# A change to a kernel

A Trainium2 kernel in raw Bass. Each change is traced through the code before it is run; then its result is given, and at the end why.

## The inputs

From the reference program:

~~~python
D_MODEL = 1024
BATCH = 1
SEQ = 512
DEPTH = 1
DEC_BATCH = 1
DEC_SEQ = 1024
PAST_LEN = 128
HEAD_DIM = 64
N_ATTN_HEADS = 8
ATTN_WIDTH = N_ATTN_HEADS * HEAD_DIM
ROT_DIM = HEAD_DIM // 4
ROPE_THETA = 500000.0
DILATED_PATTERNS = ((128, 1), (512, 4), (2048, 16))
N_SSM_HEADS = 8
SSM_HEAD_DIM = 64
SSM_WIDTH = N_SSM_HEADS * SSM_HEAD_DIM
SSM_GROUPS = 2
D_STATE = 128
CONV_K = 5
CHUNK = 128
CONV_CH = SSM_WIDTH + 2 * SSM_GROUPS * D_STATE
MIX_WIDTH = ATTN_WIDTH + SSM_WIDTH
IN_SIZES = (ATTN_WIDTH, ATTN_WIDTH, ATTN_WIDTH, SSM_WIDTH, SSM_WIDTH,
            SSM_GROUPS * D_STATE, SSM_GROUPS * D_STATE, N_SSM_HEADS, N_SSM_HEADS)
IN_WIDTH = 3 * ATTN_WIDTH + 2 * SSM_WIDTH + 2 * SSM_GROUPS * D_STATE + 2 * N_SSM_HEADS
N_EXPERTS = 16
CAPACITY_FACTOR = 2
D_FF_EXPERT = 2816
ALPHA = (2.0 * DEPTH) ** 0.25
BETA = (8.0 * DEPTH) ** -0.25
LN_EPS = 1e-5
RMS_EPS = 1e-5
kernel_name = 'hybrid_dilated_attn_ssd_ec_moe_encoder'
~~~

The reference program's inputs, by name, type and shape:

~~~text
x_prompt: float32 [1, 512, 1024]
x_sample: float32 [1, 1024, 1024]
w_in: float32 [1, 1024, 3088]
conv_w: float32 [1, 5, 1024]
conv_b: float32 [1, 1024]
dt_bias: float32 [1, 2, 8]
a_log: float32 [1, 2, 8]
d_skip: float32 [1, 8]
ssm_norm_w: float32 [1, 512]
w_out: float32 [1, 1024, 1024]
ln1_g: float32 [1, 1024]
ln1_b: float32 [1, 1024]
w_router: float32 [1, 1024, 16]
w_gate: float32 [1, 16, 1024, 2816]
w_up: float32 [1, 16, 1024, 2816]
w_down: float32 [1, 16, 2816, 1024]
ln2_g: float32 [1, 1024]
ln2_b: float32 [1, 1024]
~~~

## The kernel

This version passes the check below. Parts that the changes do not touch are left out, as marked.

~~~python
from contextlib import ExitStack
import numpy as np
import concourse.bass as bass
from concourse import mybir
F32 = mybir.dt.float32
F32R = mybir.dt.float32r
U32 = mybir.dt.uint32
ALU = mybir.AluOpType
ACT = mybir.ActivationFunctionType
P = 128
SEQS = (512, 1024)
TOK = sum(SEQS)
# ... lines 13 to 15 left out
D = 1024
KD = D // P
# ... lines 18 to 28 left out
EXPERTS = 16
CAPS = tuple(2 * s // EXPERTS for s in SEQS)
CAP = sum(CAPS)
# ... lines 32 to 43 left out
    def sb(self, name, shape, dt=F32):
        return self.ctx.enter_context(self.nc.sbuf_tensor(f"{self.tag}_{name}", shape, dt))
    def ps(self, name, shape, dt=F32):
        return self.ctx.enter_context(self.nc.psum_tensor(f"{self.tag}_{name}", shape, dt))
    def sem(self, name):
        sem = self.ctx.enter_context(self.nc.semaphore(f"{self.tag}_{name}"))
        self.numbers.append(sem.num)
        return sem
    def sems(self, name, n=2):
        return [self.sem(f"{name}{i}") for i in range(n)]
def stage_project(nc, dram, res):
# ... lines 55 to 71 left out
    with ExitStack() as ctx:
# ... lines 73 to 92 left out
        ident = m.sb("ident", [P, P])
# ... lines 94 to 143 left out
        def _(pe):
# ... lines 145 to 178 left out
            def turn(j):
# ... lines 180 to 184 left out
                for i in range(KD // 2):
                    mm = pe.transpose(ps[:, BANKS + j % 2, P * i:P * i + P],
                                      qk[j % 2][:, 2 * i:2 * i + 2, :].rearrange("p a e -> p (a e)"), ident[:])
# ... lines 188 to 201 left out
        def _(act):
            def x_part(g, k):
# ... lines 204 to 207 left out
                act.copy(xhi[:, k, 512 * g:512 * g + 512], xst[g % 2][:, k, :]).then_inc(x_hi, 1)
            def w_part(n, k):
# ... lines 210 to 218 left out
                act.copy(whi[:, k, 0:width(n)], wraw[:, k, 0:width(n)]).then_inc(w_hi, 1)
            def evict(c, g):
# ... lines 221 to 225 left out
                act.copy(raw[c % 2][:, STARTS[g]:STARTS[g] + 512], ps[:, group_xb(c, g) % BANKS, :]).then_inc(evicted, 1)
# ... lines 227 to 231 left out
            def rows(n, t, half=0):
# ... lines 233 to 235 left out
                if n in QK:
# ... lines 237 to 242 left out
                    else:
                        act.copy(qk[j % 2], src).then_inc(evicted, 1)
                elif n == V:
                    if t >= 2:
                        act.wait_ge(rows_out[t % 2], 16 * NT + 16 * (t // 2))
                    act.copy(vt[t % 2], bank).then_inc(evicted, 1)
# ... lines 249 to 253 left out
            def turned(j):
# ... lines 255 to 258 left out
                act.copy(qkT[s], ps[:, BANKS + s, :].rearrange("p (i t) -> p i t", i=KD // 2)).then_inc(qkT_ready, 1)
# ... lines 260 to 354 left out
        def _(pool):
            pool.dma_start(cs[:], dram["rope"]).then_inc(const_in, 16)
            pool.dma_start(convw[:], dram["conv"]).then_inc(const_in, 16)
            pool.dma_start(ident[:], dram["ident"]).then_inc(const_in, 16)
# ... lines 359 to 387 left out
def stage_attend(nc, dram, res):
# ... lines 389 to 408 left out
    with ExitStack() as ctx:
# ... lines 410 to 419 left out
        ident = m.sb("ident", [P, P])
# ... lines 421 to 424 left out
        tr = [m.ps(f"tr{s}", [P, 4, P]) for s in range(2)]
# ... lines 426 to 456 left out
        def _(sp):
            sp.dma_start(band[:], dram["band"]).then_inc(const_in, 16)
            sp.dma_start(comb[:], dram["comb"]).then_inc(const_in, 16)
            sp.dma_start(ident[:], dram["ident"]).then_inc(const_in, 16)
# ... lines 461 to 527 left out
        def _(pe):
# ... lines 529 to 543 left out
            def transposes(h, j):
# ... lines 545 to 548 left out
                for i in range(2 + classes(j)[2]):
                    mm = pe.transpose(tr[b][:, i, :], probs[d][:, i // 2, P * (i % 2):P * (i % 2) + P], ident[:])
# ... lines 551 to 583 left out
        def _(dve):
# ... lines 585 to 598 left out
            def copy_even(h, j):
                n = ITEMS * h + j
                if j % 2 == 0:
# ... lines 602 to 604 left out
                    dve.tensor_copy(pT[0][:, 0:tiles, :], tr[0][:, 0:tiles, :]).then_inc(copied[0], 1)
# ... lines 606 to 632 left out
        def _(act):
# ... lines 634 to 645 left out
            def copy_odd(h, j):
                n = ITEMS * h + j
                if j % 2:
# ... lines 649 to 651 left out
                    act.copy(pT[1][:, 0:tiles, :], tr[1][:, 0:tiles, :]).then_inc(copied[1], 1)
# ... lines 653 to 662 left out
            act.copy(q2[0][:], raw[0][:, 0, :]).then_inc(split_done, 1)
            act.copy(k2[0][:, :, KR:KR + RUN], by_class(raw[0][:, 1, :])).then_inc(split_done, 1)
# ... lines 665 to 667 left out
def stage_ssd(nc, dram, res):
# ... lines 669 to 673 left out
    with ExitStack() as ctx:
        m = Mem(nc, ctx, "ssd")
        tri = m.sb("tri", [P, 5, P])
        ident = m.sb("ident", [P, P])
# ... lines 678 to 749 left out
        def _(sp):
            for dst, name in ((tri, "tri"), (ident, "ident"), (dtb, "dt_bias"), (alog, "a_log"), (dsk, "d_skip")):
                sp.dma_start(dst[:], dram[name]).then_inc(const_in, 16)
            src = dram["xbc"].rearrange("(c p) t -> p c t", p=P)
            with sp.Fori(0, NT // 2) as tt:
                for s in range(2):
                    t = 2 * tt + s
                    sp.wait_ge(off_mm, t + 1)
                    sp.dma_start(xb[s][:], src[:, :, bass.ds(t * P, P)]).then_inc(xb_in[s], 16)
# ... lines 759 to 761 left out
        def _(pe):
# ... lines 763 to 768 left out
            for n, (tr, off) in enumerate(sums):
                at = 512 * (n // 3) + NT * HEADS * (n % 3)
                mm = pe.matmul(flat[:, at:at + NT * HEADS], tri[:, tr, :], dtA[:, :, off:off + HEADS], start=True, stop=True)
            mm.then_inc(sums_mm, 1)
            pe.wait_ge(pre_exp, 4)
            def to_tokens(t, tt, s):
# ... lines 775 to 778 left out
                for j in range(SSM_W // P):
                    pe.transpose(psx[:, P * j:P * j + P], xb[s][:, j, :], ident[:])
                for g in range(GROUPS):
                    mm = pe.transpose(psb[:, 0, g, :], xb[s][:, SSM_W // P + g, :], ident[:])
# ... lines 783 to 830 left out
        def _(act):
# ... lines 832 to 842 left out
            def tokens(t, s):
# ... lines 844 to 847 left out
                act.copy(xtok[s][:].rearrange("p h e -> p (h e)"), psx[:]).then_inc(tok_ready, 1)
                act.copy(btok[s][:], psb[:, 0]).then_inc(tok_ready, 1)
            def scaled(t, s):
                act.wait_ge(y_mm, t + 1)
                for d in range(2):
                    for h in range(HEADS):
                        mul = act.mul(xdt[s][:, d, h, :], psx[:, HD * h:HD * h + HD], dt[:, bass.ds(t, 1), HEADS * d + h])
# ... lines 855 to 859 left out
            def body(t, tt, s, ahead):
# ... lines 861 to 865 left out
                act.copy(stb[:, bass.ds(t, 1), :, :].rearrange("p t h e -> p (t h) e"), pss[:]).then_inc(stb_ready, 1)
# ... lines 867 to 871 left out
        def _(pool):
# ... lines 873 to 876 left out
            def sources(t, s):
                pool.wait_ge(seg_mm, t + 1)
                a = dtA[:, bass.ds(t, 1), 0:HEADS].rearrange("p t h -> p (t h)").unsqueeze(2).broadcast_to([P, HEADS, P])
                pool.tensor_tensor(rf[s][:], a, tri[:, LE:LE + 1, :].broadcast_to([P, HEADS, P]), ALU.mult).then_inc(rf_ready, 1)
            def body(t, tt, s, ahead):
                pool.wait_ge(tok_ready, 2 + 2 * t + 1)
                pool.wait_ge(st_mm, t + 1)
                for d in range(2):
                    a = wdt[:, d, bass.ds(t, 1), :].rearrange("p t h -> p (t h)").unsqueeze(2).broadcast_to([P, HEADS, HD])
# ... lines 886 to 892 left out
        def _(dve):
# ... lines 894 to 927 left out
            def sources(t, s):
                dve.wait_ge(seg_mm, t + 1)
                dve.tensor_tensor(rb[s][:], over(dtA[:, bass.ds(t, 1), HEADS:], [P, HEADS, P]),
                                  tri[:, GE:GE + 1, :].broadcast_to([P, HEADS, P]), ALU.mult).then_inc(rb_ready, 1)
            def mask_cb(t, s):
                dve.wait_ge(cb_mm, t + 1)
                dve.wait_ge(w_ready, 2 * t + 2)
                for d, tr in ((0, LE), (1, GE)):
                    dve.tensor_tensor(cb[s][:, d], psb[:, 1], tri[:, tr:tr + 1, :].broadcast_to([P, GROUPS, P]),
                                      ALU.mult).then_inc(cb_ready, 1)
            def body(t, tt, s, ahead):
# ... lines 939 to 953 left out
                dve.tensor_tensor(yo[:], pso[:], over(ex[:, FROM_START, bass.ds(t, 1), :], [P, HEADS, HD]), ALU.mult).then_inc(y_step, 1)
                dve.wait_ge(sf_step, 2 + 2 * t)
                dve.tensor_tensor(Sf[:], Sf[:], over(ex[:, ALL_F, bass.ds(t, 1), :], [P, HEADS, HD]), ALU.mult).then_inc(sf_step, 1)
# ... lines 957 to 964 left out
                out = res["y"][:, bass.ds(t, 1), :].rearrange("p t (h e) -> p (t h) e", e=HD)
# ... lines 966 to 977 left out
def stage_mix(nc, dram, res):
# ... lines 979 to 990 left out
    with ExitStack() as ctx:
        m = Mem(nc, ctx, "mix")
        whi = m.sb("whi", [P, KD, D], F32R)
# ... lines 994 to 996 left out
        ln = m.sb("ln", [P, 2, D])
        ident = m.sb("ident", [P, P])
        half = m.sb("half", [P, 1])
        rows = [m.sb(f"rows{s}", [P, D]) for s in range(ROWS)]
        junk = m.sb("junk", [P, D])
# ... lines 1002 to 1023 left out
        tr = [m.ps(f"tr{b}", [P, 4, P]) for b in "AB"]
        hr = [m.ps(f"hr{b}", [P, 4, P]) for b in "AB"]
        po = m.ps("po", [P, D])
# ... lines 1027 to 1084 left out
        def _(sp):
# ... lines 1086 to 1120 left out
            sp.dma_start(ident[:], dram["ident"]).then_inc(ident_in, 16)
# ... lines 1122 to 1138 left out
        def _(pe):
# ... lines 1140 to 1152 left out
            def turn(i):
                if not 0 <= i < NT:
                    return
                for b, (of, done) in enumerate(((att[:, 0, tile(i), :], mix_att), (y[:, tile(i), :], mix_ssm))):
# ... lines 1157 to 1159 left out
                    for j in range(4):
                        mm = pe.transpose(tr[b][:, j, :], of[:, P * j:P * j + P], ident[:])
# ... lines 1162 to 1180 left out
            def turn_rows(i):
# ... lines 1182 to 1184 left out
                for b in range(2):
                    if i:
                        pe.wait_ge(ht_ready[b], i)
                    for j in range(4):
                        at = 512 * b + P * j
                        mm = pe.transpose(hr[b][:, j, :], rows[i % ROWS][:, at:at + P], ident[:])
# ... lines 1191 to 1210 left out
            for j in range(SPAN // P):
                mm = pe.transpose(tr[0][0:LISTS * LIST, j, :], wide[:, j, :], ident[:])
            mm.then_inc(at_mm, 1)
        @block.scalar
        def _(act):
            def high(i, b):
# ... lines 1217 to 1221 left out
                act.copy(mhi[b][:], tr[b][:]).then_inc(hi_ready[b], 1)
            def copy_rows(i):
# ... lines 1224 to 1227 left out
                for b in range(2):
                    act.wait_ge(ht_mm[b], i + 1)
                    act.copy(hT[:, 4 * b:4 * b + 4, :], hr[b][:]).then_inc(ht_ready[b], 1)
            def moments(i):
# ... lines 1232 to 1238 left out
                act.activation(junk[:], of, ACT.Identity, scale=-1.0 / D, accum_out=nmean[:, at]).then_inc(mean_ready, 1)
# ... lines 1240 to 1257 left out
            def weights(k):
                act.copy(whi[:, k, :], wlo[:, k, :].bitcast(F32)).then_inc(whi_ready, 1)
# ... lines 1260 to 1275 left out
        def _(pool):
# ... lines 1277 to 1294 left out
            for n in range(-4, NT):
# ... lines 1296 to 1299 left out
                if n >= 0:
                    pool.wait_ge(var_ready, n + 1)
                    root(n, rstd, var, rstd_tmp, rstd_ready, 1.0 / D, LN_EPS)
# ... lines 1303 to 1306 left out
        def _(dve):
# ... lines 1308 to 1329 left out
            def low(i, b):
# ... lines 1331 to 1333 left out
                dve.tensor_tensor(mlo[b][:], tr[b][:], mhi[b][:].bitcast(F32), ALU.subtract).then_inc(lo_ready[b], 1)
# ... lines 1335 to 1439 left out
            dve.tensor_copy(res["affT"][:], tr[0][0:LISTS * LIST].rearrange("e j t -> e (j t)")).then_inc(at_done, 1)
            dve.wait_ge(at_done, 1)
def stage_choose(nc, dram, res):
    HALF = CAPS[1]
    A, B, PR = 0, LIST, 2 * LIST
    with ExitStack() as ctx:
        m = Mem(nc, ctx, "top")
        ident = m.sb("ident", [P, P])
        val = m.sb("val", [LISTS * LIST, HALF])
        idx = m.sb("idx", [LISTS * LIST, HALF], U32)
        valb = m.sb("valb", [EXPERTS, HALF])
        valp = m.sb("valp", [EXPERTS, CAPS[0]])
        rowa = m.sb("rowa", [EXPERTS, HALF])
        rowb = m.sb("rowb", [EXPERTS, HALF])
        rowp = m.sb("rowp", [EXPERTS, CAPS[0]])
        tok = m.sb("tok", [P, 4, EXPERTS])
        first = m.sb("first", [P, EXPERTS])
        diff = m.sb("diff", [P, EXPERTS])
        best = m.sb("best", [P, EXPERTS])
        ps = m.ps("ps", [P, 6, EXPERTS])
        const_in = m.sem("const_in")
        step = m.sem("step")
        lists_ready = m.sem("lists_ready")
        tr_mm = m.sem("tr_mm")
        done = m.sem("done")
        block = ctx.enter_context(nc.Block())
        @block.sync
        def _(sp):
            sp.dma_start(ident[:], dram["ident"]).then_inc(const_in, 16)
        @block.vector
        def _(dve):
            work = res["affT"][:]
            for r in range(HALF // 8):
                at = slice(8 * r, 8 * r + 8)
                dve.max(val[:, at], work).then_inc(step, 1)
                dve.wait_ge(step, 3 * r + 1)
                dve.max_index(idx[:, at], val[:, at], work).then_inc(step, 1)
                dve.wait_ge(step, 3 * r + 2)
                dve.match_replace(work, val[:, at], work, -1.0).then_inc(step, 1)
                dve.wait_ge(step, 3 * r + 3)
            dve.tensor_scalar(rowa[:], idx[A:A + EXPERTS, :], float(SEQS[0]), None, ALU.add).then_inc(lists_ready, 1)
            dve.tensor_copy(valb[:], val[B:B + EXPERTS, ::-1]).then_inc(lists_ready, 1)
            dve.tensor_scalar(rowb[:], idx[B:B + EXPERTS, ::-1], float(SEQS[0] + SPAN), None, ALU.add).then_inc(lists_ready, 1)
            dve.tensor_copy(valp[:], val[PR:PR + EXPERTS, 0:CAPS[0]]).then_inc(lists_ready, 1)
            dve.tensor_copy(rowp[:], idx[PR:PR + EXPERTS, 0:CAPS[0]]).then_inc(lists_ready, 1)
            dve.wait_ge(tr_mm, 1)
            dve.tensor_copy(tok[:], ps[:, 0:4, :]).then_inc(done, 1)
            dve.tensor_scalar(res["gates"][1][:], ps[0:CAPS[0], 4, :], 1.0 / ALPHA, None, ALU.mult).then_inc(done, 1)
            dve.tensor_copy(res["rows"][1][:], ps[0:CAPS[0], 5, :]).then_inc(done, 1)
            dve.wait_ge(done, 3)
            dve.tensor_tensor(best[:], tok[:, 0, :], tok[:, 2, :], ALU.max).then_inc(done, 1)
            dve.tensor_tensor(first[:], tok[:, 0, :], tok[:, 2, :], ALU.is_ge).then_inc(done, 1)
            dve.tensor_tensor(diff[:], tok[:, 1, :], tok[:, 3, :], ALU.subtract).then_inc(done, 1)
            dve.wait_ge(done, 6)
            dve.tensor_scalar(res["gates"][0][:], best[:], 1.0 / ALPHA, None, ALU.mult).then_inc(done, 1)
            dve.tensor_tensor(diff[:], diff[:], first[:], ALU.mult).then_inc(done, 1)
            dve.wait_ge(done, 8)
            dve.tensor_tensor(res["rows"][0][:], diff[:], tok[:, 3, :], ALU.add).then_inc(done, 1)
            dve.wait_ge(done, 9)
        @block.tensor
        def _(pe):
            pe.wait_ge(const_in, 16)
            pe.wait_ge(lists_ready, 5)
            one = ident[0:EXPERTS, 0:EXPERTS]
            for n, of in enumerate((val[A:A + EXPERTS, :], rowa[:], valb[:], rowb[:])):
                pe.transpose(ps[:, n, :], of, one)
            pe.transpose(ps[0:CAPS[0], 4, :], valp[:], one)
            pe.transpose(ps[0:CAPS[0], 5, :], rowp[:], one).then_inc(tr_mm, 1)
def stage_experts(nc, dram, res):
    NS, NP_ = CAPS[1], CAPS[0]
    BUFS = 6
    GU = 2 * FCH
    GR = GU + FCH
    HEAD_K = 4
    LOOP_K = 6
    WIDE = D // 512
    with ExitStack() as ctx:
        m = Mem(nc, ctx, "moe")
        raw = [m.sb(f"raw{c}", [P, KD, P]) for c in range(BUFS)]
        whi = [m.sb(f"whi{c}", [P, KD, P], F32R) for c in range(BUFS)]
        wlo = [m.sb(f"wlo{c}", [P, KD, P], F32R) for c in range(BUFS)]
        ident = m.sb("ident", [P, P])
# ... lines 1522 to 1528 stand in the diff
        prod = [m.sb(f"prod{s}", [P, CAP]) for s in range(2)]
        hid = m.sb("hid", [P, FCH, 2 * CAP], F32R)
        S_HI, P_BOTH, P_LO, S_LO = slice(0, NS), slice(NS, NS + 2 * NP_), slice(CAP, CAP + NP_), slice(CAP + NP_, 2 * CAP)
        plo = m.sb("plo", [NP_, D])
        og = [m.sb("og_s", [NS, D]), m.sb("og_p", [NP_, D])]
# ... lines 1534 to 1540 stand in the diff
        lo_done = m.sem("lo_done")
        gran_mm = m.sem("gran_mm")
        part_out = m.sem("part_out")
        summed = m.sem("summed")
        silu = m.sem("silu")
        prod_ready = m.sem("prod_ready")
        hid_hi = m.sem("hid_hi")
# ... lines 1548 to 1553 stand in the diff
        held_act = res["held_act"]
        plo_ready = m.sem("plo_ready")
        row_done = m.sem("row_done")
        srow_ready = m.sem("srow_ready")
        scat_out = m.sem("scat_out")
        scat_free = m.sem("scat_free")
        held_pool = res["held_pool"]
        block = ctx.enter_context(nc.Block())
        def experts(eng, body):
            body(0, 0, True, False)
            with eng.Fori(0, EXPERTS // 2 - 1) as ee:
                for q in range(2):
                    body(2 * ee + 1 + q, 1 - q, False, False)
            body(EXPERTS - 1, 1, False, True)
        def chunks(eng, body):
            for i in range(HEAD_K):
                body(i, 0, i)
            with eng.Fori(0, (FCH - HEAD_K) // LOOP_K) as mm:
                for i in range(HEAD_K, HEAD_K + LOOP_K):
                    body(LOOP_K * mm + i, mm, i)
        @block.sync
        def _(sp):
            sp.dma_start(ident[:], dram["ident"]).then_inc(const_in, 16)
            sp.dma_start(gate2[NP_:, :], res["gates"][1][:]).then_inc(const_in, 16)
            with sp.Fori(0, EXPERTS * GR // BUFS) as mm:
                for c in range(BUFS):
                    sp.wait_ge(lo_done, BUFS * mm + c + 1)
                    sp.dma_start(raw[c][:].rearrange("p k n -> p (k n)"),
                                 dram["w_ffn"][bass.ds(BUFS * mm + c, 1), :, :].rearrange("u p n -> p (u n)")).then_inc(raw_in[c], 16)
        @block.gpsimd
        def _(pool):
            pool.sem_inc(scat_free, 1)
            def gather(e):
                for i in range(2):
                    pool.tensor_copy(grow[i][:], res["rows"][i][:, bass.ds(e, 1)]).then_inc(grow_ready, 1)
# ... lines 1589 to 1595 stand in the diff
                pool.wait_ge(srow_ready, 2 * e + 2)
                pool.wait_ge(row_done, 4 * e + 4)
                pool.sem_inc(held_pool, 1)
                for i in range(2):
                    pool.indirect_dma_start(dram["acc"], bass.IndirectOffsetOnAxis(ap=srow[i][:], axis=0), og[i][:], None,
                                            compute_op=ALU.add).then_inc(scat_out, 16)
                pool.wait_ge(scat_out, 32 * e + 32)
                pool.sem_inc(scat_free, 1)
            gather(0)
            pool.wait_ge(tok_fill, 4)
            gather(1)
            pool.wait_ge(tok_fill, 8)
            gather(2)
            with pool.Fori(0, EXPERTS - 3) as e:
                scatter(e)
                pool.wait_ge(tok_fill, 4 * e + 12)
                gather(e + 3)
            for e in range(EXPERTS - 3, EXPERTS):
                scatter(e)
        @block.tensor
        def _(pe):
# ... lines 1617 to 1624 stand in the diff
                pe.wait_ge(summed, FCH * e + k + 1)
                for a in range(2):
                    c = (2 * i + a) % BUFS
                    pe.wait_ge(lo_done, BUFS + GR * e + 2 * k + a + 1)
                    for j in range(KD):
                        x = xgT[q][:, j, :]
                        pe.matmul(out[:, a, 0:2 * CAP], whi[c][:, j, :], x, start=(j == 0), stop=False)
                        mm = pe.matmul(out[:, a, 0:CAP], wlo[c][:, j, :], x[:, 0:CAP], start=False, stop=(j == KD - 1))
                    mm.then_inc(gran_mm, 1)
            def down(e, k):
                c = (GU + k) % BUFS
                pe.wait_ge(hid_lo, 2 * FCH * e + 2 * k + 2)
                pe.wait_ge(lo_done, BUFS + GR * e + GU + k + 1)
                hi, lo = (w[c][:].rearrange("p k n -> p (k n)") for w in (whi, wlo))
                first, last = k == 0, k == FCH - 1
                for n in range(WIDE):
                    cols = slice(512 * n, 512 * n + 512)
                    pe.matmul(dns[:, n, :], hid[:, k, S_HI], hi[:, cols], start=first, stop=False)
                    pe.matmul(dns[:, n, :], hid[:, k, S_LO], hi[:, cols], start=False, stop=False)
                    pe.matmul(dns[:, n, :], hid[:, k, S_HI], lo[:, cols], start=False, stop=last)
                    pe.matmul(dnp[:, n, :], hid[:, k, P_BOTH], hi[:, cols], start=first, stop=False)
                    mm = pe.matmul(dnp[:, n, :], hid[:, k, P_BOTH], lo[:, cols], start=False, stop=last)
                mm.then_inc(gran_mm, 1)
            def body(e, q, first, last):
                pe.wait_ge(tok_done, 4 * e + 4)
                def chunk(k, mm, i):
                    gate_up(e, k, i, q)
                    if i == 0 and not last:
                        pe.wait_ge(xg_in, 32 * e + 64)
                        if not first:
                            pe.wait_ge(row_done, 4 * e)
                        fill_tokens(e + 1, 0)
                        fill_tokens(e + 1, 1)
                    if i == 1 and not last:
                        pe.wait_ge(tok_done, 4 * e + 5)
                        fill_tokens(e + 1, 2)
                        pe.wait_ge(tok_done, 4 * e + 6)
                        fill_tokens(e + 1, 3)
                chunks(pe, chunk)
                if last:
                    pe.wait_ge(row_done, 4 * e)
                else:
                    pe.wait_ge(tok_done, 4 * e + 8)
# ... lines 1668 to 1673 stand in the diff
                    pe.wait_ge(tok_done, b - 1)
                fill_tokens(0, b)
            experts(pe, body)
        def steps(eng, start, gate_up, down, tokens, rows):
            def body(e, q, first, last):
                if not first:
                    rows(e - 1)
                def chunk(k, mm, i):
                    gate_up(e, k, mm, i)
                    if i < 2 and not last:
                        tokens(e + 1, 1 - q, 2 * i)
                        tokens(e + 1, 1 - q, 2 * i + 1)
                chunks(eng, chunk)
                for k in range(FCH):
                    if k + BUFS < FCH or not last:
                        down(e, k)
            for n in range(2):
                start(n)
            for b in range(4):
                tokens(0, 0, b)
            for n in range(2, BUFS):
                start(n)
            experts(eng, body)
            rows(EXPERTS - 1)
        @block.scalar
        def _(act):
            def split(e, n, turns):
                c = n % BUFS
                act.wait_ge(raw_in[c], 16 * (GR // BUFS * e + turns + n // BUFS + 1))
                act.copy(whi[c][:], raw[c][:]).then_inc(hi_done, 1)
            def gate_up(e, k, mm, i):
                s = i % 2
                f = FCH * e + k
                act.wait_ge(gran_mm, GR * e + 2 * k + 2)
                act.wait_ge(summed, f + 1)
                act.copy(part[s][:], gu[s][:, :, CAP:2 * CAP]).then_inc(part_out, 1)
                split(e, 2 * i + BUFS, 2 * mm)
                act.wait_ge(summed, 2 + f + 1)
                act.activation(guv[s][:, 0, :], guv[s][:, 0, :], ACT.Silu).then_inc(silu, 1)
                split(e, 2 * i + BUFS + 1, 2 * mm)
                act.wait_ge(prod_ready, f + 1)
                act.copy(hid[:, bass.ds(k, 1), 0:CAP], prod[s][:].unsqueeze(1)).then_inc(hid_hi, 1)
            def down(e, k):
                act.wait_ge(gran_mm, GR * e + GU + k + 1)
# ... lines 1718 to 1724 stand in the diff
                act.sem_inc(held_act, 1)
                for n in range(WIDE):
                    cols = slice(512 * n, 512 * n + 512)
                    act.mul(plo[:, cols], dnp[NP_:, n, :], gate2[NP_:, bass.ds(e, 1)]).then_inc(plo_ready, 1)
                for n in range(WIDE):
                    cols = slice(512 * n, 512 * n + 512)
                    act.mul(og[0][:, cols], dns[:, n, :], res["gates"][0][:, bass.ds(e, 1)]).then_inc(row_done, 1)
            act.wait_ge(const_in, 32)
# ... lines 1733 to 1738 stand in the diff
                c = n % BUFS
                dve.wait_ge(hi_done, GR * e + BUFS * turns + n + 1)
                dve.tensor_tensor(wlo[c][:], raw[c][:], whi[c][:].bitcast(F32), ALU.subtract).then_inc(lo_done, 1)
            def gate_up(e, k, mm, i):
                s = i % 2
                f = FCH * e + k
                dve.wait_ge(part_out, f + 1)
                dve.tensor_tensor(guv[s][:], gu[s][:, :, 0:CAP], part[s][:], ALU.add).then_inc(summed, 1)
                split(e, 2 * i + BUFS, 2 * mm)
                dve.wait_ge(silu, f + 1)
                dve.tensor_tensor(prod[s][:], guv[s][:, 0, :], guv[s][:, 1, :], ALU.mult).then_inc(prod_ready, 1)
                split(e, 2 * i + BUFS + 1, 2 * mm)
                dve.wait_ge(hid_hi, f + 1)
                ks = bass.ds(k, 1)
                for at, of in ((P_LO, slice(NS, CAP)), (S_LO, S_HI)):
                    dve.tensor_tensor(hid[:, ks, at], prod[s][:, of].unsqueeze(1), hid[:, ks, of].bitcast(F32),
                                      ALU.subtract).then_inc(hid_lo, 1)
            def down(e, k):
# ... lines 1757 to 1763 stand in the diff
                    cols = slice(512 * n, 512 * n + 512)
                    dve.wait_ge(plo_ready, WIDE * e + n + 1)
                    dve.scalar_tensor_tensor(og[1][:, cols], dnp[0:NP_, n, :], res["gates"][1][:, bass.ds(e, 1)], plo[:, cols],
                                             ALU.mult, ALU.add).then_inc(row_done, 1)
            steps(dve, lambda n: split(0, n, 0), gate_up, down, tokens, rows)
def stage_finish(nc, dram, res):
    with ExitStack() as ctx:
        m = Mem(nc, ctx, "fin")
        ln = m.sb("ln", [P, 2, D])
        half = m.sb("half", [P, 1])
        r = m.sb("r", [P, NT, D])
        junk = [m.sb(f"junk{s}", [P, D]) for s in range(2)]
        nmean = m.sb("nmean", [P, NT])
        var = m.sb("var", [P, NT])
        rstd = m.sb("rstd", [P, NT])
        const_in = m.sem("const_in")
        half_set = m.sem("half_set")
        held_pool = res["held_pool"]
        r_in = m.sems("r_in", NT)
        mean_ready = m.sem("mean_ready")
        var_ready = m.sem("var_ready")
        rstd_tmp = m.sem("rstd_tmp")
        rstd_ready = m.sem("rstd_ready")
        gained = m.sem("gained")
        o_ready = m.sem("o_ready")
        o_out = m.sem("o_out")
        block = ctx.enter_context(nc.Block())
        @block.sync
        def _(sp):
            for t in range(0, NT, 2):
                sp.dma_start(r[:, t, :], dram["acc"][P * t:P * t + P, :]).then_inc(r_in[t], 16)
            for t in range(NT):
                sp.wait_ge(o_ready, t + 1)
                sp.dma_start(dram["out"][P * t:P * t + P, :], r[:, t, :]).then_inc(o_out, 16)
            sp.wait_ge(o_out, 16 * NT)
        @block.scalar
        def _(act):
            for t in range(1, NT, 2):
                act.dma_start(r[:, t, :], dram["acc"][P * t:P * t + P, :]).then_inc(r_in[t], 16)
            def mean(t):
                act.wait_ge(r_in[t], 16)
                if t >= 2:
                    act.wait_ge(var_ready, t - 1)
                act.activation(junk[t % 2][:], r[:, t, :], ACT.Identity, scale=-1.0 / D, accum_out=nmean[:, t:t + 1]).then_inc(mean_ready, 1)
            def variance(t):
                act.wait_ge(mean_ready, t + 1)
                act.activation(junk[t % 2][:], r[:, t, :], ACT.Square, bias=nmean[:, t:t + 1], accum_out=var[:, t:t + 1]).then_inc(var_ready, 1)
            mean(0)
            for t in range(NT):
                if t + 1 < NT:
                    mean(t + 1)
                variance(t)
        @block.gpsimd
        def _(pool):
            pool.dma_start(ln[:], dram["ln"][:, 2:4, :]).then_inc(const_in, 16)
            pool.memset(half[:], -0.5).then_inc(half_set, 1)
            pool.wait_ge(half_set, 1)
            for t in range(NT):
                at = slice(t, t + 1)
                pool.wait_ge(var_ready, t + 1)
                pool.sem_inc(held_pool, 1)
                pool.tensor_scalar(rstd[:, at], var[:, at], 1.0 / D, LN_EPS / ALPHA ** 2, ALU.mult, ALU.add).then_inc(rstd_tmp, 1)
                pool.wait_ge(rstd_tmp, t + 1)
                pool.tensor_tensor(rstd[:, at], rstd[:, at], half[:], ALU.pow).then_inc(rstd_ready, 1)
        @block.vector
        def _(dve):
            def gain(t):
                dve.wait_ge(var_ready, t + 1)
                dve.scalar_tensor_tensor(r[:, t, :], r[:, t, :], nmean[:, t:t + 1], ln[:, 0, :], ALU.add, ALU.mult).then_inc(gained, 1)
            def shift(t):
                dve.wait_ge(gained, t + 1)
                dve.wait_ge(rstd_ready, t + 1)
                dve.scalar_tensor_tensor(r[:, t, :], r[:, t, :], rstd[:, t:t + 1], ln[:, 1, :], ALU.mult, ALU.add).then_inc(o_ready, 1)
            dve.wait_ge(const_in, 16)
            gain(0)
            for t in range(NT):
                if t + 1 < NT:
                    gain(t + 1)
                shift(t)
def residents_held(nc, ctx):
# ... lines 1844 to 1850 left out
def residents_router(nc, ctx):
    m = Mem(nc, ctx, "rtr")
    return {
        "gates": [m.sb("gates_s", [CAPS[1], EXPERTS]), m.sb("gates_p", [CAPS[0], EXPERTS])],
        "rows": [m.sb("rows_s", [CAPS[1], EXPERTS], U32), m.sb("rows_p", [CAPS[0], EXPERTS], U32)],
# ... lines 1856 to 1865 left out
def residents_state(nc, ctx):
    m = Mem(nc, ctx, "res")
    return {
        "ex": m.sb("ex", [P, 6, NT, HEADS]),
        "stb": m.sb("stb", [P, NT, HEADS, HD]),
        "wlo": m.sb("wlo", [P, KD, D], F32R),
    }
def layouts(x_prompt, x_sample, w_in, conv_w, conv_b, dt_bias, a_log, d_skip, ssm_norm_w, w_out,
            ln1_g, ln1_b, w_router, w_gate, w_up, w_down, ln2_g, ln2_b):
    a = {}
    x = np.concatenate([np.asarray(x_prompt)[0], np.asarray(x_sample)[0]], axis=0)
# ... lines 1877 to 1879 left out
    taps = np.concatenate([np.asarray(conv_w)[0], np.asarray(conv_b)[0][None]], axis=0)
# ... lines 1881 to 1886 left out
    a["ln"] = np.ascontiguousarray(np.stack([rows(ln1_g), rows(ln1_b), rows(ln2_g), rows(ln2_b)], axis=1))
# ... lines 1888 to 1892 left out
    dn = np.asarray(w_down)[0].reshape(EXPERTS, FCH, P, D)
    a["w_ffn"] = np.concatenate([gu, dn], axis=1).reshape(EXPERTS * 3 * FCH, P, D)
# ... lines 1895 to 1897 left out
    cs = np.stack([np.cos(ang), np.sin(ang)], axis=1).astype(np.float32)
# ... lines 1899 to 1904 left out
    bands = np.stack([np.where(k, 0.0, NEG) for k in kinds], axis=1).astype(np.float32)
# ... lines 1906 to 1911 left out
    a["tri"] = np.ascontiguousarray(np.stack([lt, le, lt.T, le.T, lt | lt.T | le], axis=1).astype(np.float32))
    a["ident"] = np.eye(P, dtype=np.float32)
# ... lines 1914 to 1929 left out
def kernel(**inputs):
# ... lines 1931 to 1934 left out
    dram = {name: nc.dram_tensor(f"in_{name}", a.shape, mybir.dt.from_np(a.dtype), kind="ExternalInput").ap()
            for name, a in arrays.items()}
    scratch = {"v": [TOK, AW], "qkT": [2 * AW, TOK], "xbc": [CONV_CH, TOK], "h": [TOK, D], "acc": [TOK, D],
               "att2": [TOK, AW], "ml": [TOK, 2 * HEADS], "wout": [D, D], "z": [TOK, SSM_W]}
    for name, shape in scratch.items():
        dram[name] = nc.dram_tensor(f"tmp_{name}", shape, F32, kind="Internal").ap()
    dram["out"] = nc.dram_tensor("out", [TOK, D], F32, kind="ExternalOutput").ap()
# ... lines 1942 to 1945 left out
~~~

## The check

Each version is built for the chip and then run in the instruction-level simulator with its race detector on. The run must end, and the outputs must be finite and agree with the reference within bounds. A version can fail by a data race, a semaphore race, a deadlock, NaN or inf, wrong values, a read of memory that it has not written, or a refusal by the build. The simulator fills memory that was never written with NaN and refuses most reads of bytes that still belong to an earlier tile.

## Change 1, to the kernel above

~~~diff
--- before.py
+++ after.py
@@ -1522,7 +1522,7 @@
         gate2 = m.sb("gate2", [P, EXPERTS])
         grow = [m.sb("grow_s", [NS, 1], U32), m.sb("grow_p", [NP_, 1], U32)]
         srow = [m.sb("srow_s", [NS, 1], U32), m.sb("srow_p", [NP_, 1], U32)]
-        xg = [m.sb("xg_s", [NS, D]), m.sb("xg_p", [NP_, D])]
+        xg = [m.sb("xg_s", [NS, D]), m.sb("xg_p", [P, D])]
         xgT = [m.sb(f"xgT{q}", [P, KD, 2 * CAP], F32R) for q in range(2)]
         part = [m.sb(f"part{s}", [P, 2, CAP]) for s in range(2)]
         guv = [m.sb(f"guv{s}", [P, 2, CAP]) for s in range(2)]
@@ -1534,7 +1534,7 @@
         gu = [m.ps(f"gu{s}", [P, 2, 512]) for s in range(2)]
         dns = m.ps("dns", [P, WIDE, 512])
         dnp = m.ps("dnp", [P, WIDE, 512])
-        tr = [dns[:, b, :] for b in range(2)]
+        tr = [dns[:, b, :].rearrange("p (j c) -> p j c", j=2) for b in range(2)]
         const_in = m.sem("const_in")
         raw_in = m.sems("raw_in", BUFS)
         hi_done = m.sem("hi_done")
@@ -1548,6 +1548,7 @@
         hid_lo = m.sem("hid_lo")
         grow_ready = m.sem("grow_ready")
         xg_in = m.sem("xg_in")
+        xg_pad = m.sem("xg_pad")
         tok_fill = m.sem("tok_fill")
         tok_hi = m.sem("tok_hi")
         tok_done = m.sem("tok_done")
@@ -1589,7 +1590,7 @@
                 pool.wait_ge(grow_ready, 2 * e + 2)
                 pool.sem_inc(held_pool, 1)
                 for i in range(2):
-                    pool.indirect_dma_start(xg[i][:], None, dram["h"], bass.IndirectOffsetOnAxis(ap=grow[i][:], axis=0)).then_inc(xg_in, 16)
+                    pool.indirect_dma_start(xg[i][0:CAPS[1 - i], :], None, dram["h"], bass.IndirectOffsetOnAxis(ap=grow[i][:], axis=0)).then_inc(xg_in, 16)
             def scatter(e):
                 for i in range(2):
                     pool.tensor_copy(srow[i][:], res["rows"][i][:, bass.ds(e, 1)]).then_inc(srow_ready, 1)
@@ -1617,8 +1618,8 @@
             def fill_tokens(e, b):
                 for j in range(2):
                     k = 2 * b + j
-                    pe.transpose(tr[b % 2][:, CAP * j:CAP * j + NS], xg[0][:, P * k:P * k + P], ident[:])
-                    mm = pe.transpose(tr[b % 2][:, CAP * j + NS:CAP * j + CAP], xg[1][:, P * k:P * k + P], ident[0:NP_, 0:NP_])
+                    pe.transpose(tr[b % 2][:, j, 0:P], xg[0][:, P * k:P * k + P], ident[:])
+                    mm = pe.transpose(tr[b % 2][:, j, P:2 * P], xg[1][:, P * k:P * k + P], ident[:])
                 mm.then_inc(tok_fill, 1)
             def gate_up(e, k, i, q):
                 out = gu[i % 2]
@@ -1668,6 +1669,7 @@
                 for k in range(FCH):
                     down(e, k)
             pe.wait_ge(const_in, 32)
+            pe.wait_ge(xg_pad, 1)
             pe.wait_ge(xg_in, 32)
             for b in range(4):
                 if b >= 2:
@@ -1718,7 +1720,7 @@
                 split(e, GU + k + BUFS, 0)
             def tokens(e, q, b):
                 act.wait_ge(tok_fill, 4 * e + b + 1)
-                act.copy(xgT[q][:, 2 * b:2 * b + 2, 0:CAP], tr[b % 2][:, 0:2 * CAP].rearrange("p (j c) -> p j c", j=2)).then_inc(tok_hi, 1)
+                act.copy(xgT[q][:, 2 * b:2 * b + 2, 0:CAP], tr[b % 2][:, :, 0:CAP]).then_inc(tok_hi, 1)
             def rows(e):
                 act.wait_ge(gran_mm, GR * e + GR)
                 act.wait_ge(scat_free, e + 1)
@@ -1733,6 +1735,7 @@
             steps(act, lambda n: split(0, n, 0), gate_up, down, tokens, rows)
         @block.vector
         def _(dve):
+            dve.memset(xg[1][NP_:, :], 0.0).then_inc(xg_pad, 1)
             for sem, n in ((lo_done, BUFS), (summed, 2)):
                 dve.sem_inc(sem, n)
             def split(e, n, turns):
@@ -1757,7 +1760,7 @@
                 split(e, GU + k + BUFS, 0)
             def tokens(e, q, b):
                 dve.wait_ge(tok_hi, 4 * e + b + 1)
-                dve.tensor_tensor(xgT[q][:, 2 * b:2 * b + 2, CAP:2 * CAP], tr[b % 2][:, 0:2 * CAP].rearrange("p (j c) -> p j c", j=2),
+                dve.tensor_tensor(xgT[q][:, 2 * b:2 * b + 2, CAP:2 * CAP], tr[b % 2][:, :, 0:CAP],
                                   xgT[q][:, 2 * b:2 * b + 2, 0:CAP].bitcast(F32), ALU.subtract).then_inc(tok_done, 1)
             def rows(e):
                 for n in range(WIDE):
~~~

### Trace

1. The hunks, in order.
 - `xg[1]` grows from `[NP_, D]` to `[P, D]`.
 - `tr` becomes a `[P, 2, 256]` view of each `dns` bank instead of a flat `[P, 512]` one.
 - A semaphore `xg_pad` is added.
 - The gather destination becomes `xg[i][0:CAPS[1 - i], :]`.
 - `fill_tokens` writes `tr[b % 2][:, j, 0:P]` and `[:, j, P:2 * P]`, both with the full `ident[:]`.
 - PE gains `pe.wait_ge(xg_pad, 1)` before its first fill.
 - ACT `tokens` reads `tr[b % 2][:, :, 0:CAP]`.
 - DVE gains a memset of `xg[1][NP_:, :]` with an increment of `xg_pad`.
 - DVE `tokens` reads the same new view.

2. Constants. `CAPS = (2*512//16, 2*1024//16) = (64, 128)`, so NP_ = 64, NS = 128 and CAP = 192. D = 1024 and KD = 8. WIDE = 2, so `dns` is `[128, 2, 512]` fp32, which is 2 KiB per index b: one bank each.

3. Space. `xg[1]` has 1024 fp32 per partition, 4 KiB, before and after. A tensor with fewer partitions already reserves its bytes on all 128, so the SBUF total does not move. No PSUM tensor is added, since `tr` is still a view. One more semaphore is taken through `m.sem`, the same way as its neighbours.

4. Gather destination. For i = 0, `CAPS[1]` = 128 rows of `xg[0]`, with `grow[0]` of 128 indices. For i = 1, `CAPS[0]` = 64 rows of `xg[1]`, with `grow[1]` of 64 indices. Is the index reversed by mistake? `CAPS` lists the prompt first while `xg` lists the sample first, so `1 - i` is the correct pairing. Each DMA moves the rows it moved before, and still adds 16 to `xg_in`.

5. Transpose shapes. The first takes `xg[0][:, P*k:P*k+P]`, `[128, 128]`, to `tr[:, j, 0:128]`. The second takes `xg[1][:, P*k:P*k+P]`, now 128 partitions by 128 columns, to `tr[:, j, 128:256]`, an output of 128 by 128. The identity is 128 by 128, matching the contraction of 128. In the bank, j = 0 covers columns 0 to 255 and j = 1 covers 256 to 511. The last column is 511, so neither output leaves its 2 KiB bank, as the Trainium skill's PSUM page requires of one matmul output.

6. Values. Columns 128 to 191 of each j are the 64 prompt rows; 192 to 255 are the transposed rows 64 to 127 of `xg[1]`. Could NaN in those rows spread? A transpose runs as a matmul against the identity. This version writes the pad rows before the first fill, so no NaN is left in them. `dve.memset(xg[1][NP_:, :], 0.0)` covers partitions 64 to 127 and all 1024 columns, and adds zeros only. No gather touches those partitions, so one memset serves all 16 experts.

7. Order of the memset. It is the first DVE instruction in this block and has no wait ahead of it. Its increment is attached to the memset itself, so it fires on completion. PE meets `pe.wait_ge(const_in, 32)`, `pe.wait_ge(xg_pad, 1)` and `pe.wait_ge(xg_in, 32)` before the loop of `fill_tokens(0, b)`. All later fills come after that on the same PE queue, including those inside `Fori`. `xg_pad` has one increment and one wait: no other increment can meet it. A cycle would need DVE to wait on PE before the memset, and nothing precedes it.

8. Memset beside gather(0). The gather may write `xg[1][0:64]` while the memset writes partitions 64 to 127. The partitions are disjoint, so no byte is shared. A start at partition 64 with 64 partitions is a quadrant boundary; a fp32 SBUF memset on VectorE is ordinary. Earlier stages end their blocks before this one is entered; the code that clears semaphores between stages is left out and treats names through `m.sem` alike.

9. Readers. ACT copies `tr[:, :, 0:192]`, `[128, 2, 192]` with a step of 256, into `xgT[q][:, 2b:2b+2, 0:192]`: equal shapes. DVE subtracts from the same view the `[128, 2, 192]` high part in SBUF and writes columns 192 to 383. It has one PSUM tensor input, which is allowed. Column order stays sample 0 to 127, prompt 128 to 191, so `gate_up` and the `S_HI`, `P_BOTH` slices of `hid` keep their meaning. The pad columns are read by nobody.

10. PSUM reuse over trips. First trip: b = 0 and 1 fill banks 0 and 1. For b = 2 PE waits `tok_done` 1, for b = 3 it waits 2, so DVE, which follows ACT through `tok_hi`, has finished that bank. Middle trip, e = 5: i = 0 waits `xg_in` 32*5+64 = 224 and `row_done` 20, the latter counting ACT's reads of `dns` for expert 4. Then i = 1 waits `tok_done` 25 and 26 before b = 2 and 3. The last expert fills nothing.

11. Do the 128 newly written columns per bank upset accumulation in `down`? Fills happen at chunks 0 and 1, before any `down(e, 0)`. With `last` false, PE waits `tok_done` 4e+8, so the next tokens are out. `down` at k = 0 issues a matmul with `start=first` over all 512 columns of each bank, which clears the bits over that bank and overwrites. The zeros do not survive.

12. WAR on `xg`. `pool.wait_ge(tok_fill, 4)` still precedes `gather(1)`, and the increment remains on the later transpose `mm` of each fill. The skill's TensorE page states that matmuls complete in program order, so it covers the transposes before it. Counts stay at 4 per expert.

13. Weighing. No fault was found. The riskiest new access is PE's read of `xg[1]` partitions 64 to 127, closed by `pe.wait_ge(xg_pad, 1)` against the increment on the memset of exactly those rows. The version is expected to pass with unchanged values.

Verdict before the run: it passes the check (chance of passing: 93 in 100).

### Result

The version passed the check. It also gave the right result on a Trainium2 chip.

## Why change 1 passed

A near version failed with a data race:

~~~text
RaceCondition: Serialization hazard (Pool instruction with Q7 core 0 writing SBUF partitions 64-79 then Pool instruction with Q7 core 4 writing SBUF partitions 64-79): the earlier instruction is Pool instruction #222 and engine Pool is only synchronized with Pool instructions through #221 when the current instruction issues; two Q7 cores both reading, or both writing, the same 16 SBUF partitions at the same time can corrupt data and hang the Pool engine (seen on trn2 hardware). Make the Pool engine wait for the earlier instruction's completion before it issues the current one.
Earlier instruction:
[cut]
~~~

From that version to this one:

~~~diff
--- before.py
+++ after.py
@@ -1585,5 +1585,4 @@
         def _(pool):
             pool.sem_inc(scat_free, 1)
-            pool.memset(xg[1][NP_:, :], 0.0).then_inc(xg_pad, 1)
             def gather(e):
                 for i in range(2):
@@ -1737,4 +1736,5 @@
         @block.vector
         def _(dve):
+            dve.memset(xg[1][NP_:, :], 0.0).then_inc(xg_pad, 1)
             for sem, n in ((lo_done, BUFS), (summed, 2)):
                 dve.sem_inc(sem, n)
~~~

The riskiest new access is PE's read of `xg[1]` partitions 64 to 127. No gather writes them, and each transpose contracts over all 128 partitions. `dve.memset(xg[1][NP_:, :], 0.0).then_inc(xg_pad, 1)` fills them and `pe.wait_ge(xg_pad, 1)` holds PE before the first fill.

The engine of that memset also matters. In the near version it stood on Pool, directly before `gather(0)`. The settled rule is that a Pool compute instruction counts its Q7 cores from the operand's start partition. With `xg[1][NP_:, :]` starting at 64, core 0 writes partitions 64 to 79. The next Pool compute instruction printed is `pool.tensor_copy(grow[i][:], ...)` with i = 0: 128 partitions from 0, so core 4 writes 64 to 79. The part of the message that is shown prints no operands, but core 0 on partitions 64 to 79 needs an operand that starts at 64, and the diff, which only moves this memset off Pool, removes the fault. So this is the message's pair.

The two write different tensors, so byte overlap is not the rule; the message states it: two cores both reading, or both writing, the same 16 partitions, with no completion wait between. `xg_pad` is waited on by PE, not Pool. The Trainium skill also says that consecutive Pool instructions are no barrier between cores. On VectorE the memset uses no Q7 core, so this pair disappears.

The trace in hindsight. The forecast was right. Steps 6 and 7 decided it: the padding is written, and the memset's completion increment is waited on before PE's first fill. Step 8 compared the memset only with the gather; it did not ask what the choice of engine avoids, which is what the near version shows. The end of step 8, on earlier blocks and the clearing of semaphores, rests on left-out lines. The pass settles for the check, and the reported chip run for that run, that the new identity, the views and the pad columns give right values. No run of a version with the pad rows unwritten is shown.

To carry over. When a padding memset starting at a non-zero partition is added, check its engine as well as its reader's wait: on Pool, its Q7 cores count from that start and need a completion wait or an explicit drain before a Pool instruction in which other cores write the same 16 partitions, even in another tensor.
